# A change to a kernel

A Trainium2 kernel in raw Bass. Each change is traced through the code before it is run; then its result is given, and at the end why.

## The inputs

From the reference program:

~~~python
D_MODEL = 1024
BATCH = 1
SEQ = 256
DEPTH = 2
DEC_BATCH = 8
DEC_SEQ = 1
PAST_LEN = 2048
PAGE_SIZE = 128
HD_A = 64
H_A = D_MODEL // HD_A
D_A = H_A * HD_A
W_LORA = 64
A_LORA = 64
G_LORA = 128
A_COLS = 3 * D_A + W_LORA + A_LORA + G_LORA
RWKV_GN_EPS = 6.4e-4
HD_B = 128
H_B = D_MODEL // HD_B
D_B = H_B * HD_B
CONV_W = 4
GDN_CHUNK = 64
B_COLS = 4 * D_B + 2 * H_B
IN_COLS = A_COLS + B_COLS + 2 * D_MODEL
D_FF = 2816
N_SUB = 3
FFN_RES = 0.5
RMS_EPS = 1e-6
kernel_name = 'hybrid_rwkv7_gdn_macaron_decoder_step'
_drawn_inputs = setup_inputs
def setup_inputs(seed: int = 0) -> dict:
    key = jax.random.key(seed)
    ks = jax.random.split(key, 40)
    f32 = jnp.float32
    def nrm(k, shape, s):
        return jax.random.normal(k, shape, f32) * s
    def uni(k, shape, lo, hi):
        return jax.random.uniform(k, shape, f32, minval=lo, maxval=hi)
    return {
        'x_prompt': nrm(ks[0], (BATCH, SEQ, D_MODEL), 1.0),
        'x_sample': nrm(ks[1], (DEC_BATCH, DEC_SEQ, D_MODEL), 1.0),
        'c_prompt': nrm(ks[2], (BATCH, D_MODEL), 1.0),
        'c_sample': nrm(ks[3], (DEC_BATCH, D_MODEL), 1.0),
        'state_rwkv_shift': nrm(ks[4], (DEPTH, DEC_BATCH, A_COLS), 1.0),
        'state_rwkv_wkv': nrm(ks[5], (DEPTH, DEC_BATCH, H_A, HD_A, HD_A), 0.1),
        'state_gdn_conv': nrm(ks[6], (DEPTH, DEC_BATCH, CONV_W - 1, 3 * D_B), 0.5),
        'state_gdn_ssm': nrm(ks[7], (DEPTH, DEC_BATCH, H_B, HD_B, HD_B), 0.05),
        'w_ada': nrm(ks[8], (DEPTH, D_MODEL, 3 * N_SUB * D_MODEL), 0.5 * D_MODEL ** -0.5),
        'b_ada': nrm(ks[9], (DEPTH, 3 * N_SUB * D_MODEL), 0.02),
        'norm_pre': 1.0 + nrm(ks[10], (DEPTH, N_SUB, D_MODEL), 0.1),
        'norm_post': 1.0 + nrm(ks[11], (DEPTH, N_SUB, D_MODEL), 0.1),
        'ffn_up': nrm(ks[12], (DEPTH, 2, D_MODEL, 2 * D_FF), D_MODEL ** -0.5),
        'ffn_down': nrm(ks[13], (DEPTH, 2, D_FF, D_MODEL), D_FF ** -0.5),
        'w_in': nrm(ks[14], (DEPTH, D_MODEL, IN_COLS), D_MODEL ** -0.5),
        'w_out': nrm(ks[15], (DEPTH, D_MODEL, D_MODEL), D_MODEL ** -0.5),
        'rwkv_mu': uni(ks[16], (DEPTH, A_COLS), 0.0, 1.0),
        'rwkv_w0': uni(ks[17], (DEPTH, D_A), -6.0, -1.0),
        'rwkv_w2': nrm(ks[18], (DEPTH, W_LORA, D_A), 0.5 * W_LORA ** -0.5),
        'rwkv_a0': nrm(ks[19], (DEPTH, D_A), 0.1),
        'rwkv_a2': nrm(ks[20], (DEPTH, A_LORA, D_A), A_LORA ** -0.5),
        'rwkv_g2': nrm(ks[21], (DEPTH, G_LORA, D_A), G_LORA ** -0.5),
        'rwkv_k_k': 0.85 + nrm(ks[22], (DEPTH, D_A), 0.05),
        'rwkv_k_a': 1.0 + nrm(ks[23], (DEPTH, D_A), 0.05),
        'rwkv_r_k': nrm(ks[24], (DEPTH, H_A, HD_A), 0.1),
        'rwkv_ln_w': 1.0 + nrm(ks[25], (DEPTH, D_A), 0.1),
        'rwkv_ln_b': nrm(ks[26], (DEPTH, D_A), 0.02),
        'gdn_conv': nrm(ks[27], (DEPTH, CONV_W, 3 * D_B), CONV_W ** -0.5),
        'gdn_a_log': jnp.log(uni(ks[28], (DEPTH, H_B), 1.0, 16.0)),
        'gdn_dt_bias': jnp.log(jnp.expm1(uni(ks[29], (DEPTH, H_B), 0.001, 0.1))),
        'gdn_norm_w': 1.0 + nrm(ks[30], (DEPTH, HD_B), 0.1),
    }
def setup_inputs(seed=0):
    import zlib
    import numpy as np
    out = dict(_drawn_inputs(seed))
    spreads = {}
    factors = {'rwkv_ln_b': 8.0}
    for name, (base, spread) in spreads.items():
        noise = np.random.default_rng([zlib.crc32(name.encode()), seed]).standard_normal(out[name].shape)
        drawn = base * np.exp(spread * noise) if base else spread * noise
        out[name] = __import__('jax').numpy.asarray(drawn.astype(out[name].dtype))
    for name, factor in factors.items():
        out[name] = (out[name] * factor).astype(out[name].dtype)
    return out
~~~

## The kernel

This version passes the check below. Parts that the changes do not touch are left out, as marked.

~~~python
import itertools
from contextlib import ExitStack
import concourse.bass as bass
from concourse import mybir
F32, F32R = mybir.dt.float32, mybir.dt.float32r
ALU = mybir.AluOpType
ACT = mybir.ActivationFunctionType
AX_X = mybir.AxisListType.X
P = 128
DEPTH, D = 2, 1024
NT = D // P
NPR, NS = 256, 8
T = NPR + NS
C = 64
NC = NPR // C
NROW = NS + 1
H_A, HD_A = 16, 64
H_B, HD_B = 8, 128
A_COLS = 3 * D + 64 + 64 + 128
A_TILES = A_COLS // P
Q_COLS = 3 * D
Q_TILES = Q_COLS // P
AB_COL = A_COLS + Q_COLS
Z_COL = AB_COL + 2 * H_B
IN_COLS = Z_COL + D + 2 * D
D_FF = 2816
FT = D_FF // P
# ... lines 28 to 34 stand in the diff
TILE = NT * P
HI = 3
DOWN = ((0, 8), (8, 8), (16, 6))
ADA_N = 512
ADA_BLOCKS = 9 * D // ADA_N
ADA_UNITS = 4
ADA_FIRST, ADA_FFN, ADA_MIX, EDGE = 4, 10, 18, 3
UNITS = 16
# ... lines 43 to 48 stand in the diff
Y_BANKS = (4, 1)
B16 = 16
GATHER0, FETCH0, SOLVE0, STORE0 = (18, 30, 66), (19, 31, 67), (20, 32, 68), (22, 34, 69)
CLEAR0, SCATTER0, INV0 = (29, 35, 67), (30, 36, 70), (32, 38, 72)
class Signal:
    def __init__(self, sem, step=1):
        self.sem, self.step = sem, step
        self.reset()
    def reset(self):
        self.posted, self.base, self.taken = 0, 0, {}
    def layer_ends(self):
        self.base, self.taken = self.posted, {}
    def one(self):
        self.posted += 1
        return self.step
    def all(self):
        return self.nth(self.posted)
    def next(self, eng, n=1):
        self.taken[id(eng)] = self.taken.get(id(eng), 0) + n
        return self.at(self.taken[id(eng)])
    def at(self, n):
        return self.nth(self.base + n)
    def nth(self, n):
        assert n > 0
        return self.step * n
# ... lines 74 to 88 left out
def edge_pieces(l, sub):
    return EDGE if (l, sub) in ((0, 0), (0, 1), (0, 2), (1, 0)) else 0
def weight_plan():
# ... lines 92 to 95 left out
    def edge(l, sub):
        if edge_pieces(l, sub):
            edges.append(len(plan))
        plan.extend(units(edge_pieces(l, sub)))
    for l in range(DEPTH):
# ... lines 101 to 120 left out
    slot, before, nth_load = ([0] * len(plan) for _ in range(3))
# ... lines 122 to 136 left out
def build(nc, I, O):
    ctx = ExitStack()
    with ctx:
# ... lines 140 to 163 left out
        xT = sb("xT", NT, T)
# ... lines 165 to 172 left out
        big, big_r = sb_both("big", ZG)
# ... lines 174 to 194 left out
        h_lo = h_r[:, :, :]
# ... lines 196 to 254 left out
        rs = sb("rs", T)
        pcol = sb("pcol", 3 * P)
        ncol = sb("ncol", NT + A_TILES)
        modv = sb("modv", ADA_TILES, NROW)
        mod_a = sb("mod_a", 3 * NT, NROW)
# ... lines 260 to 290 left out
        banks = [ctx.enter_context(nc.psum_tensor(f"bank{n}", [P, 512], F32)) for n in range(8)]
# ... lines 292 to 306 left out
        x_ready = signal("x_ready")
        edge_tr = signal("edge_tr")
# ... lines 309 to 318 left out
        rs_ready = signal("rs_ready")
        scaled = signal("scaled")
        cut_ready = signal("cut_ready")
        h_ready = signal("h_ready")
# ... lines 323 to 329 left out
        st_out = signal("st_out", 16)
# ... lines 331 to 433 left out
        act_chain = signal("act_chain")
        dve_chain = signal("dve_chain")
# ... lines 436 to 438 left out
        def bm(ap, n):
            return ap.unsqueeze(1).to_broadcast([ap.shape[0], n, ap.shape[1]])
# ... lines 441 to 459 left out
        def gather(act, run):
# ... lines 461 to 467 left out
            for rows, cols, part_of in blocks():
                act.dma_start(lt_blocks[part_of, :, :].rearrange("u s t -> s u t"), lt[rows, :, cols]).then_inc(block_in.sem, block_in.one())
# ... lines 470 to 506 left out
        def scatter(act, run):
# ... lines 508 to 510 left out
            for rows, cols, part_of in blocks():
                act.dma_start(into[rows, :, 2 * cols.start:2 * cols.stop], t_blocks[part_of].rearrange("u s t w -> s u (t w)")).then_inc(block_out.sem, block_out.one())
# ... lines 513 to 543 left out
        def settled(act, run):
# ... lines 545 to 547 left out
            act.copy(lt[:, :, 0:32].rearrange("p u (a t) -> p u a t", t=B16), pair_cols(both, 5, 1, 0)).then_inc(inv_c.sem, inv_c.one())
        def invert_dve(dve, run, s):
# ... lines 550 to 552 left out
            if s % 2 == 0:
                by = level[:, n - 4, :].rearrange("p (a t) -> p a t", t=1 << n).unsqueeze(1).to_broadcast([P, UNITS, 32 >> n, 1 << n])
                dve.tensor_tensor(level_cols(x_b, n, 0), level_bank(2, n), by, ALU.mult).then_inc(inv_x.sem, inv_x.one())
# ... lines 556 to 563 left out
            dve.scalar_tensor_tensor(into, level_bank(3, 4), upper[:, n - 4:n - 3], tt_1, ALU.mult, ALU.add).then_inc(inv_t.sem, inv_t.one())
# ... lines 565 to 571 left out
        slot, before, nth_load = ring_slots(plan, in_mixing, edges)
# ... lines 573 to 581 left out
        def loaded(eng, n):
            eng.wait_ge(w_in_slot[slot[n]].sem, w_in_slot[slot[n]].nth(nth_load[n]))
# ... lines 584 to 600 left out
        with nc.Block() as block:
# ... lines 602 to 678 left out
            def _(sp):
# ... lines 680 to 703 left out
                def ends(m):
                    sp.wait_ge(ends_taken.sem, ends_taken.nth(m + 1))
                    for dst, rows, n in ((O["prompt_rwkv_shift"][m].rearrange("b (j f) -> (b j) f", f=P), 26, 0),
# ... lines 707 to 709 left out
                        sp.dma_start(dst, last[0:rows, n, :]).then_inc(side_out.sem, side_out.one())
# ... lines 711 to 716 left out
                for n in sorted(range(len(plan)), key=lambda n: before[n]):
                    if lora_layer < DEPTH and before[n] >= where[(lora_layer, "down0", 3 * NT - 1)]:
                        sp.wait_ge(lin_done.sem, done((lora_layer, "down0", 3 * NT - 1)))
                        for name, rows in (("w2", HALVES[0]), ("a2", HALVES[1])):
                            sp.dma_start(lora_w2a2[rows, :], I["rwkv_" + name][lora_layer]).then_inc(lora_in.sem, lora_in.one())
# ... lines 722 to 726 left out
            for l in range(DEPTH):
                @block.tensor
                def _(pe):
                    def mm(out, lhsT, rhs, start=True, stop=True):
                        return pe.matmul(out, lhsT, rhs, start=start, stop=stop)
                    def weights(key):
                        m, n = split_no[key], where[key]
                        kt, cols = tile_size(*key[1:])
                        pe.wait_ge(lo_ready.sem, lo_ready.nth(m + 1))
                        return (w_hi[:, m % HI, 0:kt * cols].rearrange("p (k n) -> p k n", k=kt),
                                ring_r[:, slot[n], 0:kt * cols].rearrange("p (k n) -> p k n", k=kt))
                    def linear(out, key, x_hi, x_lo, start=True, stop=True):
                        hi, lo = weights((l, *key))
# ... lines 740 to 745 left out
                    def enter(outs, keys, x_hi):
                        both = [weights((l, *key)) for key in keys]
                        for k in range(NT):
                            pe.wait_ge(h_ready.sem, h_ready.next(pe))
# ... lines 750 to 755 left out
                    def ada_piece():
                        b, u = divmod(next(pe_piece), ADA_UNITS + 1)
                        if u == ADA_UNITS:
                            pe.wait_ge(ada_evicted.sem, ada_evicted.nth(b + 1))
# ... lines 760 to 764 left out
                        if u == 0 and b:
                            pe.wait_ge(ada_taken.sem, ada_taken.nth(b))
# ... lines 767 to 792 left out
                    def ffn(i_ffn):
                        for t in range(FT):
# ... lines 795 to 802 left out
                            if i_ffn == 1 and t % 2 and t // 2 < H_B:
                                n = t // 2
                                rows, e = slice(32 * (n % 4), 32 * (n % 4) + NS), n // 4
# ... lines 806 to 829 left out
                    if l == 0:
                        pe.wait_ge(sel_ready.sem, sel_ready.next(pe))
                        pe.wait_ge(pool_done.sem, pool_done.nth(2))
# ... lines 833 to 854 left out
                    def loras(s):
                        if s == 0:
                            pe.wait_ge(lora_x.sem, lora_x.next(pe))
                            pe.wait_ge(lora_in.sem, lora_in.nth(2 * (l + 1)))
# ... lines 859 to 954 left out
                    def samples(s):
# ... lines 956 to 988 left out
                        if s == 12:
                            pe.wait_ge(s_act.sem, s_act.at(3))
                            mm(banks[7][:, 64:128], ones_half[:, :], rs[:, 0:64]).then_inc(s_pe.sem, s_pe.one())
# ... lines 992 to 1011 left out
                    def group_norm(j, s):
# ... lines 1013 to 1020 left out
                        if s == 1:
                            pe.wait_ge(gn_sq.sem, gn_sq.at(j + 1))
                            mm(out[:, NPR:2 * NPR], ones_half[:, :], gn_square).then_inc(gn_sum.sem, gn_sum.one())
                            if j == 0:
                                pe.wait_ge(g2_in.sem, g2_in.nth(3 + l))
# ... lines 1026 to 1109 left out
                    if l == 0:
                        pe.wait_ge(ada_taken.sem, ada_taken.nth(ADA_MIX + ADA_FFN - 4))
                    else:
                        pe.wait_ge(ada_taken.sem, ada_taken.nth(len(ada)))
# ... lines 1114 to 1130 left out
                    def sample_rows():
                        pe.wait_ge(zeroed.sem, zeroed.next(pe))
                        for n in range(H_B):
                            g, e = n % 4, n // 4
                            rows = slice(32 * g, 32 * g + NS)
# ... lines 1136 to 1183 left out
                    for o in range(NT):
                        if o >= 4:
                            pe.wait_ge(out_taken.sem, out_taken.at(base + o - 3))
                        linear(banks[o % 4][:, 0:T], ("out", o), hi_out, h_lo)
# ... lines 1188 to 1193 left out
                def _(act):
# ... lines 1195 to 1198 left out
                    def load_parameters(m):
# ... lines 1200 to 1216 left out
                        act.dma_start(O["sample_gdn_conv"][m, :, 0:2, :], I["state_gdn_conv"][m, :, 1:3, :]).then_inc(st_out.sem, st_out.one())
                    def ada_piece():
                        b, u = divmod(next(act_piece), ADA_UNITS + 1)
                        if u == ADA_UNITS - 1:
                            act.wait_ge(lin_done.sem, done((ada[b][0], "ada", ADA_UNITS * ada[b][1] + u)))
                            act.copy(ada_rows[:, :], banks[7][:, 0:ADA_N // 2]).then_inc(ada_evicted.sem, ada_evicted.one())
                            act.wait_ge(ada_evicted.sem, ada_evicted.all())
                        elif u == ADA_UNITS:
                            act.wait_ge(ada_sum.sem, ada_sum.nth(b + 1))
                            act.copy(modv[:, 4 * ada[b][1]:4 * ada[b][1] + 4, :],
                                     banks[7][:, 256:256 + 4 * NROW].rearrange("p (m r) -> p m r", m=4)).then_inc(ada_taken.sem, ada_taken.one())
# ... lines 1228 to 1231 left out
                    def rsqrt(out, ss, scale, eps):
                        act.activation(out, ss, ACT.Ln, bias=epsc[:, eps:eps + 1], scale=scale).then_inc(act_chain.sem, act_chain.one())
                        act.wait_ge(act_chain.sem, act_chain.all())
                        return act.activation(out, out, ACT.Exp, scale=-0.5)
                    def square_input(start=False, m=None):
                        for j in range(NT):
                            if j == 0 or not start:
                                act.wait_ge(x_ready.sem, x_ready.next(act))
                            act.activation(h[:, j, :], xT[:, j, :], ACT.Square).then_inc(sq_ready.sem, sq_ready.one())
                            if m and j == 6:
                                ada_pieces(edge_pieces(*m))
                        if start:
# ... lines 1244 to 1262 stand in the diff
                        act.wait_ge(rs_ready.sem, rs_ready.all())
                    def leave(o, bank, key, sub, square, scale=1.0):
                        act.wait_ge(lin_done.sem, done((l, *key)))
                        act.activation(square, bank[:, 0:T], ACT.Square, scale=scale).then_inc(sq_ready.sem, sq_ready.one())
                        act.activation(y[:, o, 0:NPR], bank[:, 0:NPR], ACT.Copy, scale=mod_g[:, NT * sub + o, 0:1])
                        act.copy(y[:, o, NPR:T], bank[:, NPR:T]).then_inc(out_taken.sem, out_taken.one())
                    def ffn(i_ffn):
                        enter(2 * i_ffn, hi_ffn)
                        act.preload_act_table_set(SILU_TANH)
                        for t in range(FT):
# ... lines 1273 to 1283 left out
                            if i_ffn == 1 and l + 1 < DEPTH and t == 2:
# ... lines 1285 to 1297 left out
                    if l == 0:
                        act.preload_act_table_set(SILU_TANH)
                        load_parameters(0)
                        act.wait_ge(pool_done.sem, pool_done.nth(2))
                        act.wait_ge(edge_tr.sem, edge_tr.nth(1))
                        act.activation(c32[:, :, 0:NROW], banks[6][:, 0:72].rearrange("p (r j) -> p j r", j=NT), ACT.Silu).then_inc(c_ready.sem, c_ready.one())
                        act.preload_act_table_set(LN_EXP)
                        act.wait_ge(pool_done.sem, pool_done.nth(3))
                        act.dma_start(masks[64:128, :, :], masks[0:64, :, :]).then_inc(g2_in.sem, g2_in.one())
                        act.dma_start(level[64:128, :, :], level[0:64, :, :]).then_inc(g2_in.sem, g2_in.one())
                        act.wait_ge(edge_tr.sem, edge_tr.nth(2))
                        for n in range(4):
                            a, j = n // 2, 4 * (n % 2)
                            act.copy(xT[:, j:j + 4, a * P:(a + 1) * P], banks[n][:, :].rearrange("p (j t) -> p j t", j=4))
                        act.copy(xT[:, :, NPR:T], banks[5][:, 0:64].rearrange("p (b j) -> p j b", j=NT)).then_inc(x_ready.sem, x_ready.one())
# ... lines 1313 to 1322 left out
                    def dense(t):
# ... lines 1324 to 1340 left out
                        else:
                            if i == NT:
                                act.wait_ge(y_done.sem, y_done.at(NC))
                            if i == NT + 7:
                                act.wait_ge(st_out.sem, st_out.all())
                                act.wait_ge(side_out.sem, side_out.nth(12 * (l + 1)))
                            o = act.copy(gates[:, i - NT, :], src)
                        o.then_inc(out_taken.sem, out_taken.one())
                    def loras(s):
                        for j in (2 * s, 2 * s + 1):
                            for g, bias in enumerate((w0, a0)):
                                act.wait_ge(lora_done.sem, lora_done.at(2 * j + g + 1))
                                act.activation(qk[:, NT * g + j, 3:T + 3], banks[2 + 2 * (j % 2) + g][:, 0:T], ACT.Sigmoid,
                                               bias=bias[:, j:j + 1]).then_inc(lora_taken.sem, lora_taken.one())
                    def prep(j, s):
                        if s == 0:
# ... lines 1357 to 1359 left out
                            act.activation(sq_t, pa[:, NT + j, 0:NPR], ACT.Square, scale=k_k[:, j:j + 1]).then_inc(kksq.sem, kksq.one())
                        if s == 1:
# ... lines 1362 to 1368 left out
                            act.activation(e_n, gc_i, ACT.Exp, scale=EXP_MHALF).then_inc(eg_ready.sem, eg_ready.one())
                            act.wait_ge(kkss.sem, kkss.at(j + 1))
                            rsqrt(rs_t, banks[6][:, 0:NPR], 1.0, 1).then_inc(kkrs.sem, kkrs.one())
                            act.copy(eg_end[:, j, :], e65[:, :, C]).then_inc(ends_eg.sem, ends_eg.one())
                        if s == 3:
# ... lines 1374 to 1378 left out
                            act.copy(pa[:, 2 * NT + j, 0:NPR], banks[3][:, 0:256]).then_inc(prod_act.sem, prod_act.one())
                    def conv_tap(m):
# ... lines 1381 to 1386 left out
                        act.activation(conv_acc[m], qk[:, i, 0:NPR], ACT.Copy, scale=convw[:, 0, i:i + 1]).then_inc(conv_tapped.sem, conv_tapped.one())
# ... lines 1388 to 1391 left out
                    def rwkv_seq(c, s):
                        if s == 0:
                            act.wait_ge(ws_done.sem, ws_done.at(c + 1))
                            act.copy(ws_a, banks[2][:, :].rearrange("p (j d) -> p j d", j=NT)).then_inc(ws_taken.sem, ws_taken.one())
# ... lines 1396 to 1398 left out
                        if s == 2:
                            act.wait_ge(y_done.sem, y_done.at(c + 1))
                            act.copy(pa[:, 0:NT, c * C:(c + 1) * C], banks[5][:, :].rearrange("p (j t) -> p j t", j=NT)).then_inc(y_taken.sem, y_taken.one())
                    def last_state():
                        act.wait_ge(mo_done.sem, mo_done.next(act))
                        act.copy(ws_a, banks[2][:, :].rearrange("p (j d) -> p j d", j=NT)).then_inc(mo_taken.sem, mo_taken.one())
                        act.wait_ge(mo_taken.sem, mo_taken.all())
                        for g in range(2):
                            act.dma_start(O["prompt_rwkv_wkv"][l, 0].rearrange("(j g) v k -> g v j k", g=2)[g],
                                          ws_a[64 * g:64 * g + 64, :, :]).then_inc(st_out.sem, st_out.one())
# ... lines 1409 to 1422 left out
                    def unit_scale(n):
# ... lines 1424 to 1428 left out
                        i.then_inc(act_chain.sem, act_chain.one())
                        act.wait_ge(act_chain.sem, act_chain.all())
                        act.activation(unit_rs_t, unit_rs_t, ACT.Exp, scale=-0.5).then_inc(unit_rs.sem, unit_rs.one())
                    def rows(s):
                        r3, r4 = g_row[3][0:8, :], g_row[4][0:8, :]
                        if s == 0:
                            act.wait_ge(y_done.sem, y_done.at(NC))
                            act.wait_ge(out_taken.sem, out_taken.at(NT + A_TILES + Q_TILES + 2))
                            act.activation(r3, abr[0:8, 0, :], ACT.Abs, bias=adt[0:8, 1:2]).then_inc(act_chain.sem, act_chain.one())
                            act.wait_ge(act_chain.sem, act_chain.all())
                            act.activation(r3, r3, ACT.Exp, scale=-1.0).then_inc(act_chain.sem, act_chain.one())
                            act.wait_ge(act_chain.sem, act_chain.all())
# ... lines 1441 to 1462 left out
                    def head_pair(i):
# ... lines 1464 to 1468 left out
                        for c in range(NC):
                            rows = banks[6][:, c * P:(c + 1) * P]
# ... lines 1471 to 1481 left out
                    def samples(s):
                        if s == 0:
                            act.wait_ge(swa_ready.sem, swa_ready.next(act))
                            act.wait_ge(sg_done.sem, sg_done.next(act))
                            act.activation(sv[:, 0, :, :].rearrange("p b j -> p j b"), swa[:, 0:NT, :], ACT.Exp, scale=-EXP_MHALF).then_inc(s_act.sem, s_act.one())
# ... lines 1487 to 1490 left out
                        if s == 3:
                            act.wait_ge(sv_pe.sem, sv_pe.next(act))
                            act.copy(svt[:, :, :], banks[6][:, 0:6 * C].rearrange("p (n d) -> p n d", n=6)).then_inc(svt_ready.sem, svt_ready.one())
                        if s == 10:
                            act.wait_ge(ys_pe.sem, ys_pe.next(act))
                            act.copy(pa[:, 0:NT, NPR:T], banks[7][:, 0:64].rearrange("p (b j) -> p j b", j=NT)).then_inc(ys_done.sem, ys_done.one())
                        if s == 11:
                            act.wait_ge(s_pe.sem, s_pe.at(4))
                            act.activation(rs[:, 0:64], banks[7][:, 0:64], ACT.Square).then_inc(s_act.sem, s_act.one())
                        if s == 12:
                            act.wait_ge(s_pe.sem, s_pe.at(5))
                            rsqrt(rs[:, 64:128], banks[7][:, 64:128], 1.0 / HD_A, 2).then_inc(s_act.sem, s_act.one())
                    def silus(s):
                        if 0 <= s < 2:
                            act.wait_ge(out_taken.sem, out_taken.at(NT + A_TILES + Q_TILES + 2 + NT))
                            ts = slice(4 * s, 4 * s + 4)
                            act.activation(zs[:, ts, :], zs[:, ts, :], ACT.Silu).then_inc(act_chain.sem, act_chain.one())
                        for g in ((), (0,), (1, 2), (3,))[s] if 0 <= s < 4 else ():
                            act.wait_ge(out_taken.sem, out_taken.at(NT + PROJ - 4 * (3 - g)))
                            ts = slice(4 * g, 4 * g + 4)
                            act.activation(gates[:, ts, :], gates[:, ts, :], ACT.Tanh, scale=0.5).then_inc(silu_tanh.sem, silu_tanh.one())
# ... lines 1512 to 1611 left out
                    def post_scale(c):
                        act.wait_ge(post_ss.sem, post_ss.at(c + 1))
                        if c and c < NC:
                            act.wait_ge(scaled.sem, scaled.at(2 * NT + c))
                        bank = banks[3 if c < NC else 0][:, 0:512 if c < NC else 64]
                        rsqrt(post_t[c][0], bank.rearrange("p (n t) -> p n t", n=H_B), 1.0 / HD_B, 0).then_inc(post_rs.sem, post_rs.one())
                    def post_cut(c):
                        act.wait_ge(scaled.sem, scaled.next(act))
                        act.copy(hi_out[:, :, post_cols[c]], y[:, :, post_cols[c]]).then_inc(cut_ready.sem, cut_ready.one())
                    for c in range(NC):
                        act.wait_ge(gc_y.sem, gc_y.at(c + 1))
                        post_square(c, [banks[b][:, 0:4 * C] for b in Y_BANKS]).then_inc(gc_yc.sem, gc_yc.one())
                        if c == 0:
                            act.wait_ge(sp_tr.sem, sp_tr.next(act))
                            act.copy(vk_rows, banks[3][:, :]).then_inc(sp_rows.sem, sp_rows.one())
# ... lines 1627 to 1643 left out
                    act.dma_start(O["prompt_gdn_ssm"][l, 0].rearrange("h k v -> k h v"), g_states[(NC - 1) % 2][:, :, :]).then_inc(st_out.sem, st_out.one())
                    def state_piece(t):
                        n, even = t // 2 - 1, t % 2 == 0
                        if t and even and n < H_B:
                            act.wait_ge(s2_done.sem, s2_done.at(n + 1))
                            act.dma_start(sample_state(O["sample_gdn_ssm"][l], n), gs_kept[n % 3]).then_inc(gk_out[n % 3].sem, gk_out[n % 3].one())
# ... lines 1650 to 1652 left out
                        if t in (2 * SAMP_STEPS + 1, 4 * SAMP_STEPS + 1):
                            vh = t // (2 * SAMP_STEPS) - 1
                            act.wait_ge(samp_done.sem, samp_done.at(vh + 1))
                            for g in range(2):
                                act.dma_start(
                                    state_ap(O["sample_rwkv_wkv"][l], g, vh),
                                    samp_both[vh][64 * g:64 * g + 64, :, :].rearrange("p v k -> p (v k)")).then_inc(samp_out.sem, samp_out.one())
                    def state_load(o):
                        if o < 3:
                            act.dma_start(gs_kept[o], sample_state(I["state_gdn_ssm"][l], o)).then_inc(gk_in[o].sem, gk_in[o].one())
                        elif o < 7:
# ... lines 1664 to 1673 left out
                    act.wait_ge(st_out.sem, st_out.all())
                @block.vector
                def _(dve):
                    def tt(out, a, b, op=ALU.mult):
                        return dve.tensor_tensor(out, a, b, op)
                    def stt(out, a, s, b, op0, op1):
                        return dve.scalar_tensor_tensor(out, a, s, b, op0, op1)
                    def take_parameters():
                        dve.wait_ge(tr_done.sem, tr_done.next(dve))
                        for g, rows in enumerate((120, 83, 96)):
                            i = dve.tensor_copy(pcol[:, g * P:g * P + rows], banks[4][:, g * P:g * P + rows])
# ... lines 1685 to 1689 left out
                        dve.tensor_scalar(ncol[:, 0:NT], k_a, -1.0, 1.0, ALU.mult, ALU.add)
                        dve.tensor_scalar(ncol[:, NT:NT + A_TILES], mu, -1.0, 1.0, ALU.mult, ALU.add)
                        tt(shp[:, :, :], shp[:, :, :], bc(mu, NS)).then_inc(dve_chain.sem, dve_chain.one())
                        dve.wait_ge(dve_chain.sem, dve_chain.all())
                    def conditioning(first, last):
                        dve.wait_ge(ada_taken.sem, ada_taken.nth(ada.index((l, last - 1)) + 1))
                        m = slice(4 * first, 4 * last)
                        tt(modv[:, m, :], modv[:, m, :], bc(bada[:, m], NROW), ALU.add).then_inc(dve_chain.sem, dve_chain.one())
                        dve.wait_ge(dve_chain.sem, dve_chain.all())
                    def scales(s):
                        sub, m = slice(NT * s, NT * (s + 1)), 3 * NT * s
                        stt(mod_a[:, sub, :], modv[:, m + NT:m + 2 * NT, :], 1.0, bc(npre[:, sub], NROW), ALU.add, ALU.mult).then_inc(dve_chain.sem, dve_chain.one())
                        dve.wait_ge(dve_chain.sem, dve_chain.all())
                    def gate_of(s):
                        sub, m = slice(NT * s, NT * (s + 1)), 3 * NT * s
# ... lines 1705 to 1734 stand in the diff
                        tt(ys, ys, mod_g[:, NT * s:NT * (s + 1), 1:NROW]).then_inc(dve_chain.sem, dve_chain.one())
                        dve.wait_ge(dve_chain.sem, dve_chain.all())
                        dve.wait_ge(rs_ready.sem, rs_ready.next(dve))
                        for j in range(NT + 1):
                            if j < NT:
                                tt(y[:, j, :], y[:, j, :], rs[:, :]).then_inc(dve_chain.sem, dve_chain.one())
                                normed = dve_chain.all()
                            if j:
                                dve.wait_ge(dve_chain.sem, before_it)
                                tt(xT[:, j - 1, :], xT[:, j - 1, :], y[:, j - 1, :], ALU.add).then_inc(x_ready.sem, x_ready.one())
                            before_it = normed
                    def next_layer():
                        dve.wait_ge(ada_taken.sem, ada_taken.nth(ada.index((l + 1, ADA_FFN - 1)) + 1))
                        m = slice(0, 4 * ADA_FFN)
                        tt(modv[:, m, :], modv[:, m, :], bc(bada[:, m], NROW), ALU.add).then_inc(dve_chain.sem, dve_chain.one())
# ... lines 1750 to 1753 left out
                    def ffn(i_ffn):
                        sub_in(2 * i_ffn, hi_ffn)
                        for t in range(FT):
                            for g in range(2):
                                ahead(dve, low, (l, f"up{i_ffn}", 2 * t + g))
                            if i_ffn == 0 and l == 0 and t == GATE_AT:
# ... lines 1760 to 1768 left out
                            tt(hid_lo[:, t, :], hid, hid_hi[:, t, :].bitcast(F32), ALU.subtract).then_inc(hid_ready.sem, hid_ready.one())
                            dve.wait_ge(hid_ready.sem, hid_ready.all())
                            if i_ffn == 1:
                                state_piece(t)
                        for n in range(3 * NT):
                            ahead(dve, low, (l, f"down{i_ffn}", n))
                        if i_ffn == 0 and l == 0:
                            conditioning(ADA_FIRST + 2, ADA_FFN)
                            scales(1)
                        if i_ffn == 1 and l + 1 < DEPTH:
                            take_parameters()
# ... lines 1780 to 1786 stand in the diff
                    for m in range(0 if l else 2):
                        low(dve, m)
                    ffn(0)
                    sub_in(1, hi_in)
                    if l == 0:
                        dve.wait_ge(pool_done.sem, pool_done.nth(3))
                        dve.wait_ge(g2_in.sem, g2_in.nth(2))
                        stt(centre[:, :], ones_half[:, :], -1.0 / HD_A, ident[:, :], ALU.mult, ALU.add)
                        dve.tensor_reduce(upper[:, :], level[:, :, :], AX_X, ALU.add).then_inc(dve_chain.sem, dve_chain.one())
                        dve.wait_ge(dve_chain.sem, dve_chain.all())
                        for n in range(2):
                            i = dve.tensor_scalar(upper[:, n:n + 1], upper[:, n:n + 1], 0.5 ** (4 + n), 1.0, ALU.mult, ALU.add)
# ... lines 1799 to 1803 left out
                    def dense(t):
                        k, (kind, i) = t, TILES[t]
                        ahead(dve, low, (l, kind, i))
                        if k < A_TILES:
                            dve.wait_ge(out_taken.sem, out_taken.at(NT + k + 1))
                            stt(pa[:, i, 1:NPR], banks[k % 2][:, 0:NPR - 1], mu[:, i:i + 1], pa[:, i, 1:NPR], ALU.mult,
# ... lines 1810 to 1814 left out
                    def prep(j, s):
                        r, k, v = (pa[:, NT * n + j, 0:NPR] for n in range(3))
                        if s == 0:
# ... lines 1818 to 1820 left out
                            dve.tensor_scalar(f_t, sa[j], k_a[:, j:j + 1], ncol[:, j:j + 1], ALU.mult, ALU.add)
                            dve.tensor_tensor_scan(gc_i, carry[:, 0:NPR], sw[j], 0.0, ALU.mult, ALU.add).then_inc(scanned.sem, scanned.one())
                        if s == 2:
# ... lines 1824 to 1829 left out
                            stt(kkn, k, k_k[:, j:j + 1], rs_t, ALU.mult, ALU.mult)
                            settle(tt(kp_t, f_t, k))
                            tt(kb_t, kkn, sa[j])
                            stt(rkk, r, r_k[:, j:j + 1], kp_t, ALU.mult, ALU.mult)
# ... lines 1834 to 1839 left out
                        if s == 3:
# ... lines 1841 to 1845 left out
                            for dst, bank in ((prod_b, 4), (prod_k, 5)):
                                i = tt(dst[:, us, :], banks[bank][:, :].rearrange("p (u t) -> p u t", u=NC),
                                       bm(masks[:, :, :].rearrange("p a t -> p (a t)"), NC))
# ... lines 1849 to 1886 left out
                    def rows(s):
                        row = [r[0:8, :] for r in g_row]
                        if s == 0:
# ... lines 1890 to 1897 left out
                            tt(row[2][:, 0:NPR].rearrange("p (c t) -> p c t", t=C),
                               gcv[:, :, C - 1:C].to_broadcast([8, NC, C]), gcv, ALU.subtract).then_inc(gdn_rows_d.sem, gdn_rows_d.one())
                        if s == 1:
# ... lines 1901 to 1904 left out
                            stt(row[7], row[6], -1.0, row[1], ALU.mult, ALU.mult).then_inc(rows_ready.sem, rows_ready.one())
# ... lines 1906 to 1988 left out
                    def sample_step(s):
# ... lines 1990 to 1997 left out
                        if s == 9:
                            v_t = svt[:, 4, :]
                            settle(stt(ssm_t[:, 1, :], ssm[:, 0, :], ssm_c[:, 0:1], ssm[:, 1, :], ALU.mult, ALU.subtract))
                            stt(ssm[:, 1, :], v_t, ssm_c[:, 1:2], ssm_t[:, 1, :], ALU.mult, ALU.subtract).then_inc(ys_ready.sem, ys_ready.one())
# ... lines 2002 to 2062 left out
                    def post(c):
# ... lines 2064 to 2067 left out
                        tt(yc, yc, pa[:, 0:NT, post_cols[c]], ALU.add).then_inc(scaled.sem, scaled.one())
                    def post_low(c):
                        dve.wait_ge(cut_ready.sem, cut_ready.next(dve))
                        tt(h_lo[:, :, post_cols[c]], y[:, :, post_cols[c]], hi_out[:, :, post_cols[c]].bitcast(F32), ALU.subtract).then_inc(merged.sem, merged.one())
# ... lines 2072 to 2119 left out
                    def state_piece(t):
# ... lines 2121 to 2132 left out
                        if t and t % 2 == 0 and n <= 2 * SAMP_STEPS:
                            vh, step = divmod(n - 1, SAMP_STEPS)
                            st, vs = samp_both[vh], slice(32 * vh, 32 * vh + 32)
                            if step == 0:
                                dve.wait_ge(sa_in[vh].sem, sa_in[vh].next(dve, 2))
                                i = tt(st, st, bm(w_s, 32))
                            elif step == 1:
                                i = tt(samp_t, bc(ssm[:, 0, vs], C), bm(b_s, 32))
                            elif step == 2:
                                i = tt(st, st, samp_t, ALU.subtract)
                            elif step == 3:
                                i = tt(samp_t, bc(v_s[:, vs], C), bm(k_s, 32))
# ... lines 2145 to 2153 left out
                        ahead(dve, low, (l, "out", o))
                    for e in range(2):
                        i = tt(vnx[:, e, :, :], bm(vnrow[:, e, :], NS), bc(delta[:, :], P))
                    i.then_inc(vnx_ready.sem, vnx_ready.one())
                    dve.wait_ge(vnx_ready.sem, vnx_ready.all())
                    sub_out(1)
                    ffn(1)
                for s in signals:
                    if s is not x_ready:
# ... lines 2163 to 2191 stand in the diff
        "state_gdn_ssm", "w_ada", "b_ada", "norm_pre", "norm_post", "ffn_up", "ffn_down", "w_in", "w_out", "rwkv_mu",
        "rwkv_w0", "rwkv_w2", "rwkv_a0", "rwkv_a2", "rwkv_g2", "rwkv_k_k", "rwkv_k_a", "rwkv_r_k", "rwkv_ln_w",
        "rwkv_ln_b", "gdn_conv", "gdn_a_log", "gdn_dt_bias", "gdn_norm_w"]
_OUTS = [("y_prompt", (1, NPR, D)), ("y_sample", (NS, 1, D)),
         ("prompt_rwkv_shift", (DEPTH, 1, A_COLS)), ("prompt_rwkv_wkv", (DEPTH, 1, H_A, HD_A, HD_A)),
         ("prompt_gdn_conv", (DEPTH, 1, 3, Q_COLS)), ("prompt_gdn_ssm", (DEPTH, 1, H_B, HD_B, HD_B)),
         ("sample_rwkv_shift", (DEPTH, NS, A_COLS)), ("sample_rwkv_wkv", (DEPTH, NS, H_A, HD_A, HD_A)),
         ("sample_gdn_conv", (DEPTH, NS, 3, Q_COLS)), ("sample_gdn_ssm", (DEPTH, NS, H_B, HD_B, HD_B))]
def kernel(**inputs):
# ... lines 2201 to 2214 left out
~~~

## The check

Each version is built for the chip and then run in the instruction-level simulator with its race detector on. The run must end, and the outputs must be finite and agree with the reference within bounds. A version can fail by a data race, a semaphore race, a deadlock, NaN or inf, wrong values, a read of memory that it has not written, or a refusal by the build. The simulator fills memory that was never written with NaN and refuses most reads of bytes that still belong to an earlier tile.

## Change 1, to the kernel above

~~~diff
--- before.py
+++ after.py
@@ -28,7 +28,7 @@
 PROJ = A_TILES + Q_TILES + 2 + 3 * NT
 ADA_TILES = 9 * NT
 FFN_RES = 0.5
-BEHIND, GATE_AT = 3, 16
+GATE_AT = 16
 RMS_EPS, L2A_EPS, L2B_EPS, GN_EPS = 1e-6, 1e-12, 1e-6, 6.4e-4
 EXP_MHALF = 0.6065306597126334
 RING = 5
@@ -43,6 +43,7 @@
 HALVES = (slice(0, 64), slice(64, 128))
 LN_EXP, SILU_TANH, SIGMOID = "natural_log_exp_and_others", "silu_and_others", "sigmoid_and_others"
 TURNS = 76
+X_DONE = 1 + 3 * DEPTH * NT
 PREP0, CONV0, SEQ0, MOUT, LAST_AT = 5, 28, 42, 54, 55
 UNIT0, ROWS0, HEAD0, GN0, SAMP0, SILU0 = 55, 55, 58, 63, 67, 72
 HEADS = (0, 4, 1, 5, 2, 6, 3, 7)
@@ -1244,19 +1245,10 @@
                             ada_pieces(ADA_UNITS)
                         normalise()
                     def enter(sub, hi):
-                        for j in range(NT + 1):
-                            if j < NT:
-                                if l or sub:
-                                    act.wait_ge(scaled.sem, scaled.next(act))
-                                elif j == 0:
-                                    act.wait_ge(scaled.sem, scaled.next(act, NT))
-                                act.activation(h[:, j, 0:NPR], h[:, j, 0:NPR], ACT.Identity, bias=modv[:, 3 * NT * sub + j, 0:1],
-                                               scale=mod_a[:, NT * sub + j, 0:1]).then_inc(act_chain.sem, act_chain.one())
-                                affine = act_chain.all()
-                            if j:
-                                act.wait_ge(act_chain.sem, before_it)
-                                act.copy(hi[:, j - 1, :], h[:, j - 1, :]).then_inc(cut_ready.sem, cut_ready.one())
-                            before_it = affine
+                        for j in range(NT):
+                            act.wait_ge(scaled.sem, scaled.next(act))
+                            act.activation(hi[:, j, 0:NPR], h[:, j, 0:NPR], ACT.Identity,
+                                           bias=modv[:, 3 * NT * sub + j, 0:1]).then_inc(cut_ready.sem, cut_ready.one())
                     def normalise():
                         act.wait_ge(ss_done.sem, ss_done.next(act))
                         rsqrt(rs[:, :], banks[0][:, 0:T], 1.0, 0).then_inc(rs_ready.sem, rs_ready.one())
@@ -1705,30 +1697,30 @@
                         stt(mod_g[:, sub, :], modv[:, m + 2 * NT:m + 3 * NT, :], FFN_RES,
                             bc(npost[:, sub], NROW), ALU.mult, ALU.mult).then_inc(dve_chain.sem, dve_chain.one())
                         dve.wait_ge(dve_chain.sem, dve_chain.all())
-                    def scaled_x(j):
-                        tt(h[:, j, 0:NPR], xT[:, j, 0:NPR], rs[:, 0:NPR]).then_inc(scaled.sem, scaled.one())
-                    def first_scales():
+                    def sub_in(s, hi):
+                        rows, bias = y[:, :, NPR:T], modv[:, 3 * NT * s:3 * NT * s + NT, :]
+                        def scaled_x(j):
+                            stt(h[:, j, 0:NPR], xT[:, j, 0:NPR], mod_a[:, NT * s + j, 0:1], rs[:, 0:NPR],
+                                ALU.mult, ALU.mult).then_inc(scaled.sem, scaled.one())
+                        dve.wait_ge(x_ready.sem, x_ready.all())
+                        tt(rows, xT[:, :, NPR:T], mod_a[:, NT * s:NT * (s + 1), 1:NROW]).then_inc(dve_chain.sem, dve_chain.one())
+                        dve.wait_ge(dve_chain.sem, dve_chain.all())
                         dve.wait_ge(rs_ready.sem, rs_ready.next(dve))
-                        tt(h[:, :, NPR:T], xT[:, :, NPR:T], bm(rs[:, NPR:T], NT)).then_inc(dve_chain.sem, dve_chain.one())
-                        for j in range(1, NT):
-                            scaled_x(j)
-                    def sub_in(s, hi):
-                        begun = l == 0 and s == 0
-                        hs, shift = h[:, :, NPR:T], modv[:, 3 * NT * s:3 * NT * s + NT, 1:NROW]
-                        if not begun:
-                            dve.wait_ge(rs_ready.sem, rs_ready.next(dve))
-                            tt(hs, xT[:, :, NPR:T], bm(rs[:, NPR:T], NT)).then_inc(dve_chain.sem, dve_chain.one())
+                        scaled_x(0)
+                        tt(rows, rows, bm(rs[:, NPR:T], NT)).then_inc(dve_chain.sem, dve_chain.one())
+                        scaled_x(1)
                         dve.wait_ge(dve_chain.sem, dve_chain.all())
-                        for b, op in ((mod_a[:, NT * s:NT * (s + 1), 1:NROW], ALU.mult), (shift, ALU.add)):
-                            tt(hs, hs, b, op).then_inc(dve_chain.sem, dve_chain.one())
-                            dve.wait_ge(dve_chain.sem, dve_chain.all())
-                        for j in range(NT + BEHIND):
-                            if j < (1 if begun else NT):
-                                scaled_x(j)
-                            if j >= BEHIND:
-                                n = j - BEHIND
-                                dve.wait_ge(cut_ready.sem, cut_ready.next(dve))
-                                tt(h_lo[:, n, :], h[:, n, :], hi[:, n, :].bitcast(F32), ALU.subtract).then_inc(h_ready.sem, h_ready.one())
+                        tt(rows, rows, bias[:, :, 1:NROW], ALU.add).then_inc(dve_chain.sem, dve_chain.one())
+                        dve.wait_ge(dve_chain.sem, dve_chain.all())
+                        dve.tensor_copy(hi[:, :, NPR:T], rows).then_inc(dve_chain.sem, dve_chain.one())
+                        dve.wait_ge(dve_chain.sem, dve_chain.all())
+                        tt(h_lo[:, :, NPR:T], rows, hi[:, :, NPR:T].bitcast(F32), ALU.subtract)
+                        for j in range(NT):
+                            dve.wait_ge(cut_ready.sem, cut_ready.next(dve))
+                            stt(h_lo[:, j, 0:NPR], h[:, j, 0:NPR], bias[:, j, 0:1], hi[:, j, 0:NPR].bitcast(F32),
+                                ALU.add, ALU.subtract).then_inc(h_ready.sem, h_ready.one())
+                            if j + 2 < NT:
+                                scaled_x(j + 2)
                     def sub_out(s):
                         dve.wait_ge(out_taken.sem, out_taken.at((NT, NT + PROJ + NT, NT + PROJ + 2 * NT)[s]))
                         ys = y[:, :, NPR:T]
@@ -1780,7 +1772,6 @@
                             next_layer()
                         sub_out(2 * i_ffn)
                     if l == 0:
-                        first_scales()
                         take_parameters()
                         conditioning(0, ADA_FIRST)
                         scales(0)
@@ -2163,29 +2154,29 @@
                         s.layer_ends()
             @block.tensor
             def _(pe):
-                pe.wait_ge(x_ready.sem, x_ready.nth(1 + 3 * NT * DEPTH))
-                for a in range(2):
-                    for j in range(NT):
+                for j in range(NT):
+                    pe.wait_ge(x_ready.sem, x_ready.nth(X_DONE - NT + j + 1))
+                    for a in range(2):
                         n = a * NT + j
                         pe.transpose(banks[n // 4][:, (n % 4) * P:(n % 4 + 1) * P], xT[:, j, a * P:(a + 1) * P], ident[:, :])
-                for j in range(NT):
                     i = pe.transpose(banks[4 + j // 4][0:NS, (j % 4) * P:(j % 4 + 1) * P], xT[:, j, NPR:T], ident[:, :])
-                i.then_inc(edge_tr.sem, edge_tr.one())
+                    if j % 4 == 3:
+                        i.then_inc(edge_tr.sem, edge_tr.one())
             @block.scalar
             def _(act):
-                act.wait_ge(edge_tr.sem, edge_tr.nth(3))
-                flat = y[:, :, :].rearrange("p j t -> p (j t)")
-                for n in range(4):
-                    i = act.copy(flat[:, n * 512:(n + 1) * 512], banks[n][:, :])
-                i.then_inc(act_chain.sem, act_chain.one())
-                hf = h[:, :, :].rearrange("p j t -> p (j t)")
-                for n in range(2):
-                    i = act.copy(hf[0:NS, n * 512:(n + 1) * 512], banks[4 + n][0:NS, :])
-                i.then_inc(act_chain.sem, act_chain.one())
+                flat = h[:, :, :].rearrange("p j t -> p (j t)")[:, 0:2 * D].rearrange("p (a g f) -> p a g f", a=2, g=2)
+                hf = big[:, 0:D]
+                rows = O["y_prompt"][0].rearrange("(a p) (g f) -> p a g f", p=P, g=2)
+                for g in range(2):
+                    act.wait_ge(edge_tr.sem, edge_tr.nth(3 + g))
+                    for a in range(2):
+                        i = act.copy(flat[:, a, g, :], banks[2 * a + g][:, :])
+                    i.then_inc(act_chain.sem, act_chain.one())
+                    act.wait_ge(act_chain.sem, act_chain.all())
+                    act.dma_start(rows[:, :, g, :], flat[:, :, g, :]).then_inc(st_out.sem, st_out.one())
+                    act.copy(hf[0:NS, g * 512:(g + 1) * 512], banks[4 + g][0:NS, :]).then_inc(act_chain.sem, act_chain.one())
                 act.wait_ge(act_chain.sem, act_chain.all())
-                act.dma_start(O["y_prompt"][0].rearrange("(a p) f -> p a f", p=P),
-                                          flat[:, 0:2 * D].rearrange("p (a f) -> p a f", a=2)).then_inc(st_out.sem, st_out.one())
-                act.dma_start(O["y_sample"].rearrange("b a f -> (b a) f"), hf[0:NS, 0:D]).then_inc(st_out.sem, st_out.one())
+                act.dma_start(O["y_sample"].rearrange("b a f -> (b a) f"), hf[0:NS, :]).then_inc(st_out.sem, st_out.one())
                 act.wait_ge(st_out.sem, st_out.all())
                 assert next(pe_piece) == next(act_piece) == len(ada) * (ADA_UNITS + 1)
 _INS = ["x_prompt", "x_sample", "c_prompt", "c_sample", "state_rwkv_shift", "state_rwkv_wkv", "state_gdn_conv",
~~~

### Trace

1. The hunks, in order.
 - Constants: `BEHIND` goes, and `X_DONE = 1 + 3 * DEPTH * NT` = 49 comes.
 - ScalarE `enter`: one Identity from `h[:, j, 0:NPR]` straight into `hi`, with bias only. It touches `scaled` and `cut_ready`.
 - VectorE: `first_scales` goes. `sub_in` keeps the sample columns in `y[:, :, NPR:T]`, folds `mod_a` into `scaled_x`, and writes the sample part of `hi` and `h_lo` itself. It touches `x_ready`, `rs_ready`, `dve_chain`, `scaled`, `cut_ready`, `h_ready`.
 - The call of `first_scales()` goes.
 - Ending: PE transposes per tile j into banks 0 to 5. ScalarE copies by half g into `h` and `big[:, 0:D]`, and DMAs each half of `h`.

2. Constants. The printed uses of `BEHIND` were in the old `sub_in`, now gone. `x_ready` gets 1 post from ScalarE at the start and NT = 8 per `sub_out`, three per layer, two layers: 1 + 48 = 49. `layer_ends` leaves `posted` alone and `nth` is `self.step * n`, so the count runs through. `X_DONE` is right.

3. Arithmetic. The old form was h = x·rs, then h·mod_a + bias, hi = round(h), lo = h − hi. The new form is h = x·mod_a·rs, hi = round(h + bias), lo = (h + bias) − hi. VectorE and ScalarE both compute in fp32 internally, by the Trainium skill's engine pages, so any difference is at rounding level. The sample columns take `mod_a[..., 1:NROW]`, rs, `bias[:, :, 1:NROW]`. Shapes are [128, 8, 8] on both sides. Column 0 of `mod_a` and `modv` serves the prompt, as before.

4. Counts of `scaled`. Does removing `next(act, NT)` break later users? Each `sub_in` posts 8: `scaled_x(0)`, `scaled_x(1)`, then j+2 for j = 0..5. ScalarE takes 8 in `enter`. After two of them the layer's value is 16, and `post_scale` waits `at(2 * NT + c)` while `post_cut` takes the next ones. Both agree. `cut_ready` posts 8 and VectorE takes 8; `h_ready` posts 8 and PE takes 8 in its k loop.

5. Can the pipeline lock? For j = 0, ScalarE needs scaled 1, already posted before any `cut_ready` wait. For j = 5, VectorE waits cut 6, needing scaled 6, which was posted in trip j = 3. For j = 7 it needs scaled 8, posted in trip 5. No cycle appears.

6. Order on `h`, tile j. `scaled_x(j)` writes. ScalarE reads after `scaled`. VectorE waits `cut_ready`, reads `h[:, j]` and overwrites the same elements through `h_lo`. The wait on ScalarE, itself behind `scaled`, closes both the VectorE read-after-write and the write over ScalarE's read. Elementwise in place at equal addresses is harmless. The squares that lay in `h` were read by PE before `ss_done`, hence before `rs_ready`, which VectorE awaits before `scaled_x(0)` and before writing `h_lo[:, :, NPR:T]`.

7. Order on the sample rows. The first `tt(rows, ...)` is followed by a chain wait. The second multiplies by rs, then `scaled_x(1)`, then the chain wait. The bias add and the copy to `hi` each have one too. The final subtract carries no increment; the first `stt` into `h_lo` does, on the same VectorE queue, which the skill gives as strict FIFO. Does PE see the subtract finished when it sees `h_ready` 1? The `stt` comes after it on that FIFO, with a DRAIN between operations, and its increment fires at completion. The neighbour `tt(kb_t, ...)` pattern relies on the same in-order finish. PE's read of `hi` samples is covered by the explicit wait plus `h_ready`.

8. Who may still use `y[:, :, NPR:T]` when it is first written, before `rs_ready`? For s > 0, and for layer 1, the last readers are the `x_ready` adds of `sub_out`, all behind `x_ready.all()`. ScalarE's writes to `y` were taken by `out_taken` before `sub_out`. For layer 0, s = 0, `x_ready.all()` is 1, ScalarE's post after `edge_tr` 2; it orders both the xT read and any staging read by those transposes. For s = 0 and s = 2 the next writer is `leave`, after matmuls that need `h_ready`. Aliases of `y`, `hi_ffn` and `hi_in` are in left-out lines.

9. Write of `hi[:, :, NPR:T]` moved from ScalarE to VectorE. Earlier PE readers precede the sum matmuls on PE, in program order, so `ss_done` then `rs_ready` cover them. ScalarE's earlier accesses precede its `rs_ready` post. `scales` and `conditioning` precede on VectorE with waits. ScalarE's read of `modv` bias comes after `scaled`, hence after conditioning.

10. Start of layer 0. VectorE now reaches `take_parameters` without first awaiting `rs_ready`. Its waits `tr_done` and `ada_taken` are posted by PE and ScalarE, neither of which needed the first `scaled` posts before `enter`. `rs_ready.next` is taken in `sub_in`, the same number. `rs` stays untouched until `enter` in the printed lines.

11. Ending, PE. j = 0 waits 42, the first add of the last `sub_out`; j = 3 waits 45; j = 7 waits 49. n = j gives bank 0 for j < 4 and 1 above; n = 8 + j gives 2 then 3; samples give 4 then 5. Half 0 uses banks 0, 2, 4 and half 1 uses 1, 3, 5. `edge_tr` had 2 posts, so 3 and 4 follow. ScalarE reading half 0 while PE writes half 1 shares no bank. The last earlier readers of banks 0 to 3, `leave` and `rsqrt` from bank 0, precede `rs_ready`, hence x 42.

12. Ending, ScalarE. `flat` needs 2048 of `h`'s 8·264 = 2112 columns. `banks[2*a+g]` holds rows a and column half g, matching `rows[:, :, g, :]`. The copies finish before the DMA through the chain wait. VectorE may still be reading `y` for tiles 4..7, which explains the move to `h`; its reads are `y`, `rs`, `xT`, not `h`. The last squares were consumed before `rs_ready`. `big[0:8, 0:1024]`: PE's last reads of operands there precede `ss_done`. Whether an output DMA of sample state still reads `big` cannot be told, since the placement and waits are left out.

13. Weighing. Counts, order and values close. The riskiest new access is the early write of `y[:, :, NPR:T]`, closed by `dve.wait_ge(x_ready.sem, x_ready.all())`; next is the copy into `big`, closed for PE by `x_ready` 45. The remaining doubt is aliasing in unprinted lines. The forecast is a pass.

Verdict before the run: it passes the check (chance of passing: 82 in 100).

### Result

The version passed the check.

## Why change 1 passed

A near version failed with a data race:

~~~text
RaceCondition: Single-core race (core 0)
WRITE(y) without proper synchronization with prior op READ(y) which is DVE instruction #2130, but this WRITE is only synchronized with DVE instructions through #2128.
Prior Instruction I-26538 : DVE TensorTensor wait:S[dve_chain]>=746 out=[dt.float32@xT_set+1056:[[2112, 128], [1, 264]]] in=[dt.float32@xT_set+1056:[[2112, 128], [1, 264]], dt.float32@y_set+1056:[[2112, 128], [1, 264]]] op=AluOpType.add  update:S[x_ready]++1
Current Instruction I-26585 : ACT TensorCopy out=[dt.float32@y_set+1024:[[2112, 128], [1, 512]]] in=[dt.float32@bank2_set:[[512, 128], [1, 512]]]  update:S[act_chain]++1
~~~

From that version to this one:

~~~diff
--- before.py
+++ after.py
@@ -2165,6 +2165,6 @@
             @block.scalar
             def _(act):
-                flat = y[:, :, :].rearrange("p j t -> p (j t)")[:, 0:2 * D].rearrange("p (a g f) -> p a g f", a=2, g=2)
-                hf = h[:, :, :].rearrange("p j t -> p (j t)")
+                flat = h[:, :, :].rearrange("p j t -> p (j t)")[:, 0:2 * D].rearrange("p (a g f) -> p a g f", a=2, g=2)
+                hf = big[:, 0:D]
                 rows = O["y_prompt"][0].rearrange("(a p) (g f) -> p a g f", p=P, g=2)
                 for g in range(2):
@@ -2177,5 +2177,5 @@
                     act.copy(hf[0:NS, g * 512:(g + 1) * 512], banks[4 + g][0:NS, :]).then_inc(act_chain.sem, act_chain.one())
                 act.wait_ge(act_chain.sem, act_chain.all())
-                act.dma_start(O["y_sample"].rearrange("b a f -> (b a) f"), hf[0:NS, 0:D]).then_inc(st_out.sem, st_out.one())
+                act.dma_start(O["y_sample"].rearrange("b a f -> (b a) f"), hf[0:NS, :]).then_inc(st_out.sem, st_out.one())
                 act.wait_ge(st_out.sem, st_out.all())
                 assert next(pe_piece) == next(act_piece) == len(ada) * (ADA_UNITS + 1)
~~~

The change most easily breaks in the ending, which no longer waits for all of `x_ready` before its first transpose. PE now waits `X_DONE - NT + j + 1`. The fourth tile therefore needs only 45, and the first half goes to ScalarE on `edge_tr` 3 while VectorE's last `sub_out` still works on tiles 4 to 7.

The near version staged that half in `y`. Its copy from bank 2 (a = 1, g = 0) writes columns 1024 to 1535. Tile 4 of `y` is columns 1056 to 1319, and its reader is the add that posts 46. In the `sub_out` loop the add of tile 4 is the second instruction after the add of tile 3, with the multiply of tile 5 between them, which fits the message's "through #2128" against "#2130".

The line that keeps this version right is `flat = h[:, :, :]...`. In the printed `sub_out`, VectorE's remaining work touches `y`, `rs` and `xT`, not `h`. The sample rows moved in turn to `big[:, 0:D]`, since `flat` now fills 2048 of `h`'s 2112 columns.

The rule, from the message, is that a write needs a wait covering the earlier read by another engine. The simulator pass shows the new places are ordered there; it settles nothing about the chip.

The trace in hindsight. Step 12 decided it: it names VectorE still reading `y` for tiles 4 to 7 and ties the move to `h` to that, which is exactly the near version's race. Step 11's 42, 45 and 49 recount correctly, as do 16 for `scaled` and 2112 columns. Step 13 ranks the early `y[:, :, NPR:T]` write above this place, a weaker choice. The aliases of `y` in step 8 and the possible output DMA from `big` in step 12 rested on left-out lines; the pass settles both for the simulator. Step 6 on the squares, step 7's neighbour pattern and step 10's claim about what posts `tr_done` also leaned on unprinted lines. Step 7's use of DRAIN is weaker support than the increment on the later `stt`.

To carry over. When a final all-tiles wait is split into per-tile waits, list what the producing engine still reads for the later tiles, and check that each early copy's column range misses those bytes.
